# A change to a kernel

A Trainium2 kernel in raw Bass. Each change is traced through the code before it is run; then its result is given, and at the end why.

## The inputs

From the reference program:

~~~python
D_MODEL = 1024
BATCH = 1
SEQ = 256
DEPTH = 2
ATTN_HEAD_DIM = 64
ATTN_HEADS = D_MODEL // (2 * ATTN_HEAD_DIM)
ATTN_WIDTH = ATTN_HEADS * 2 * ATTN_HEAD_DIM
Q_BLOCK = 128
NUM_BUCKETS = 32
MAX_EXACT = NUM_BUCKETS // 2
MAX_DISTANCE = 128
SSD_D_INNER = 2 * D_MODEL
SSD_HEAD_DIM = 64
SSD_HEADS = SSD_D_INNER // SSD_HEAD_DIM
SSD_GROUPS = 4
SSD_D_STATE = 128
SSD_CONV = 4
SSD_CHUNK = 128
SSD_CONV_DIM = SSD_D_INNER + 2 * SSD_GROUPS * SSD_D_STATE
SSD_IN_DIM = 2 * SSD_D_INNER + 2 * SSD_GROUPS * SSD_D_STATE + SSD_HEADS
FFN_DIM = D_MODEL * 7 // 2
N_EXPERTS = 8
TOP_K = 2
NORM_EPS = 1e-6
kernel_name = "hybrid_diffattn_ssd_moe"
_drawn_inputs = setup_inputs
def setup_inputs(seed: int = 0) -> dict:
    key = jax.random.key(seed)
    ks = iter(jax.random.split(key, 40))
    n_even = (DEPTH + 1) // 2
    n_odd = DEPTH // 2
    def nrm(shape, scale):
        return jax.random.normal(next(ks), shape, jnp.float32) * scale
    def gain(shape):
        return 1.0 + nrm(shape, 0.02)
    dt0 = jnp.exp(jax.random.uniform(next(ks), (n_odd, SSD_HEADS), jnp.float32)
                  * (math.log(0.1) - math.log(0.001)) + math.log(0.001))
    dt_bias = dt0 + jnp.log(-jnp.expm1(-dt0))
    a_log = jnp.log(jax.random.uniform(next(ks), (n_odd, SSD_HEADS), jnp.float32, minval=1.0, maxval=16.0))
    return {
        "x": nrm((BATCH, SEQ, D_MODEL), 1.0),
        "rel_bias": nrm((NUM_BUCKETS, ATTN_HEADS), 0.5),
        "norm_mix": gain((DEPTH, D_MODEL)),
        "norm_ffn": gain((DEPTH, D_MODEL)),
        "attn_w_in": nrm((n_even, D_MODEL, 3 * ATTN_WIDTH), D_MODEL ** -0.5),
        "attn_q_gain": gain((n_even, ATTN_HEAD_DIM)),
        "attn_k_gain": gain((n_even, ATTN_HEAD_DIM)),
        "attn_lambda": nrm((n_even, 4, ATTN_HEAD_DIM), 0.1),
        "attn_subln": gain((n_even, 2 * ATTN_HEAD_DIM)),
        "attn_w_out": nrm((n_even, ATTN_WIDTH, D_MODEL), ATTN_WIDTH ** -0.5),
        "ffn_w_gate": nrm((n_even, D_MODEL, FFN_DIM), D_MODEL ** -0.5),
        "ffn_w_up": nrm((n_even, D_MODEL, FFN_DIM), D_MODEL ** -0.5),
        "ffn_w_down": nrm((n_even, FFN_DIM, D_MODEL), FFN_DIM ** -0.5),
        "ssd_w_in": nrm((n_odd, D_MODEL, SSD_IN_DIM), D_MODEL ** -0.5),
        "ssd_conv_w": nrm((n_odd, SSD_CONV, SSD_CONV_DIM), SSD_CONV ** -0.5),
        "ssd_conv_b": nrm((n_odd, SSD_CONV_DIM), 0.02),
        "ssd_dt_bias": dt_bias,
        "ssd_a_log": a_log,
        "ssd_d": gain((n_odd, SSD_HEADS)),
        "ssd_norm": gain((n_odd, SSD_D_INNER)),
        "ssd_w_out": nrm((n_odd, SSD_D_INNER, D_MODEL), SSD_D_INNER ** -0.5),
        "moe_router": nrm((n_odd, D_MODEL, N_EXPERTS), D_MODEL ** -0.5),
        "moe_w_gate": nrm((n_odd, N_EXPERTS, D_MODEL, FFN_DIM), D_MODEL ** -0.5),
        "moe_w_up": nrm((n_odd, N_EXPERTS, D_MODEL, FFN_DIM), D_MODEL ** -0.5),
        "moe_w_down": nrm((n_odd, N_EXPERTS, FFN_DIM, D_MODEL), FFN_DIM ** -0.5),
    }
def setup_inputs(seed=0):
    import zlib
    import numpy as np
    out = dict(_drawn_inputs(seed))
    spreads = {}
    factors = {}
    for name, (base, spread) in spreads.items():
        noise = np.random.default_rng([zlib.crc32(name.encode()), seed]).standard_normal(out[name].shape)
        drawn = base * np.exp(spread * noise) if base else spread * noise
        out[name] = __import__('jax').numpy.asarray(drawn.astype(out[name].dtype))
    for name, factor in factors.items():
        out[name] = (out[name] * factor).astype(out[name].dtype)
    return out
~~~

## The kernel

This version passes the check below. Parts that the changes do not touch are left out, as marked.

~~~python
import math
from contextlib import ExitStack
import numpy as np
import concourse.bass as bass
from concourse import mybir
F32 = mybir.dt.float32
F32R = mybir.dt.float32r
I32 = mybir.dt.int32
ALU = mybir.AluOpType
ACT = mybir.ActivationFunctionType
AX_X = mybir.AxisListType.X
P = 128
D = 1024
KD = D // P
T = 256
TT = T // P
HEADS = 8
HD = 64
# ... lines 19 to 23 left out
SH = 32
HPG = SH // GROUPS
# ... lines 26 to 32 left out
BUCKETS = 32
# ... lines 34 to 45 left out
NCONST = _at
NORM_MIX, NORM_FFN, CONV_B, SSD_NORM, SUBLN, Q_GAIN, K_GAIN = 0, 16, 32, 56, 72, 73, 74
ROWS_B = 75
NDIST = 2 * P + P - 1
def constants():
    c = np.zeros((P, NCONST), np.float32)
# ... lines 52 to 58 left out
    put("mean_hd", (i[:, None] // HD == i[None, :] // HD) / HD)
# ... lines 60 to 68 left out
    put("odd_even", i[:, None] % 2 == i[None, :] // HD)
# ... lines 70 to 73 left out
    exact = BUCKETS // 2
    large = exact + (np.log(np.maximum(n, 1).astype(np.float32) / np.float32(exact)) / np.float32(math.log(128 / exact))
                     * np.float32(BUCKETS - exact)).astype(np.int32)
    bucket = np.where(n < exact, n, np.minimum(large, BUCKETS - 1))
    hot = np.zeros((BUCKETS + 1, NDIST), np.float32)
    for j in range(NDIST):
        hot[BUCKETS if dist[j] < 0 else bucket[j], j] = 1.0
    return c, hot
# ... lines 82 to 86 left out
        self.eng, self.sem, self.n = eng, sem, 0
# ... lines 88 to 91 left out
class Banks:
# ... lines 93 to 100 left out
    def claim(self, pe, name):
        b, k = self.at[name][:2]
        if k:
            pe.wait_ge(self.free[b], k)
    def finish(self, ins, name):
        assert self.at[name][3] is None
        ins.then_inc(self.full[self.at[name][0]], 1)
    def ready(self, eng, name):
        b, _, k, tile = self.at[name]
        if tile:
            self.tile_end(eng, tile)
        else:
            eng.wait_ge(self.full[b], k + 1)
    def release(self, ins, name):
        ins.then_inc(self.free[self.at[name][0]], 1)
# ... lines 116 to 122 stand in the diff
QK_SCALE_AT = {7: 0, 11: 1, 16: 2, 19: 3}
QK_MEAN_BANK = [6, 6, 0, 2]
SCORES_AT = {12: 0, 13: 1, 14: 2, 15: 3, 20: 4, 21: 5, 22: 6, 23: 7}
WEIGHTS_AT = {at + 1: h for at, h in SCORES_AT.items()}
TURN_AT = {at + 2: h for at, h in SCORES_AT.items()}
V_AT = {20: 0, 24: 1}
VALUES_AT = {21: 0, 22: 1, 25: 2, 26: 3}
O_MEAN_AT = {at + 1: b for at, b in VALUES_AT.items()}
O_SCALE_AT = {at + 2: b for at, b in VALUES_AT.items()}
VALUES_BANK = [1, 7, 4, 5]
O_MEAN_BANK = [0, 0, 6, 6]
def dense_tiles():
    tiles = []
    for t in range(2):
        tiles += [("attn_q", t), ("attn_k", t)]
# ... lines 138 to 154 left out
def hybrid_trunk(nc, x, rel_bias, norm_mix, norm_ffn, attn_w_in, attn_q_gain, attn_k_gain, attn_lambda,
                 attn_subln, attn_w_out, ffn_w_gate, ffn_w_up, ffn_w_down, ssd_w_in, ssd_conv_w, ssd_conv_b,
                 ssd_dt_bias, ssd_a_log, ssd_d, ssd_norm, ssd_w_out, moe_router, moe_w_gate, moe_w_up,
                 moe_w_down, const, hot, out):
# ... lines 159 to 165 left out
    with ExitStack() as ctx:
        def sb(name, shape, dt=F32):
            return ctx.enter_context(nc.sbuf_tensor(name, shape, dt))
        def sem(name):
            return ctx.enter_context(nc.semaphore(name))
        cst = sb("cst", [P, NCONST])
        colA = sb("colA", [P, 96])
        colB = sb("colB", [P, 80])
        rows = sb("rows", [P, 2, P])
        dcol = sb("dcol", [P, 16])
        small = sb("small", [P, 64])
        rstd = sb("rstd", [P, T + TT])
        relb = sb("relb", [BUCKETS + 1, HEADS])
# ... lines 179 to 182 left out
        def act_parts(at, *shape):
            names = " ".join("abcd"[:len(shape)])
            at += SPLITS * 2 * QUARTER
            return split_mem[:, at:at + int(np.prod(shape))].rearrange(
                f"p ({names}) -> p {names}", **{"abcd"[i]: n for i, n in enumerate(shape)})
# ... lines 188 to 201 left out
        def carve(spec, region, at, end):
            got = []
            for shape in spec:
                n = int(np.prod(shape))
                v = region[:, at:at + n]
                if len(shape) > 1:
                    names = " ".join("abc"[:len(shape)])
                    v = v.rearrange(f"p ({names}) -> p {names}", **{"abc"[i]: s for i, s in enumerate(shape)})
# ... lines 210 to 214 left out
        qT, kT, V, oT, bias, A, L, lam_in, st, sqb, rq = carve(
            [(HEADS, T), (HEADS, T), (TT, D), (HEADS, T), (HEADS, T), (2, 384), (2, 2 * 384), (4 * HD,), (2, 16),
# ... lines 217 to 219 left out
        (xsT, BT, CT, xd, xw, Bn, cbm, stS, dec, eC, cvb, wdt, dtv, dta, da, acs, w0, alog, rg) = carve(
            [(16, T), (4, T), (4, T), (2, 2 * 512), (2, 512), (2, P), (2, 2 * P), (2, 512), (4, 512), (2, 512),
             (2, 512), (KD, SH), (TT, SH), (TT, SH), (TT, SH), (TT, SH), (SH,), (2, SH), (2, T)], *LAYER)
        zr = slot_mem(3).rearrange("p (b t) -> p b t", b=16)
        xr = slot_mem(3)[:, 2048:4096].rearrange("p (b n) -> p b n", b=4)
        xin = slot_mem(3)[:, 0:TT * D].rearrange("p (a b) -> p a b", a=TT)
        AT = slot_mem(3)[:, 0:HEADS * 384].rearrange("p (h n) -> p h n", h=HEADS)
        onehot, ubias = tables[0:BUCKETS + 1, 0:NDIST], tables[0:HEADS, 384:384 + NDIST]
# ... lines 228 to 236 left out
        next_weight, this_weight = small[0:SLOTS, 41:42], small[0:SLOTS, 42:43]
        next_rate, this_rate = small[0:SLOTS, 43:44], small[0:SLOTS, 44:45]
        squared = small[:, 46:48]
        dense_in_slot = [sum(1 for n in range(1, ND) if DENSE_SLOT[n % DENSE_RING] == s) for s in range(RING)]
        def weights_landed(eng, n, q):
# ... lines 242 to 244 left out
            elif q == 0:
# ... lines 246 to 251 left out
        def quarter(w, q):
            n = w.shape[1] // 4
            return w[:, n * q:n * (q + 1), :]
        def C(name, n=P):
            a, b = CONSTS[name]
            return cst[0:n, a:b]
# ... lines 258 to 341 left out
            eng.wait_ge(w_used, job * 4 * NE + (WQ + 4 * EXPERT[tile] + 4))
        def job_ready(eng, name, job):
            b = J.at[name][0]
            alone = [n for n, (bb, *_) in J.at.items() if bb == b and n[0] != "g"]
            eng.wait_ge(full[b], job * len(alone) + (FULL_BASE[b] + alone.index(name) + 1))
        def job_claim(eng, name, job):
            b, k = J.at[name][:2]
            eng.wait_ge(free[b], job * USES[b] + (BASE[b] + k))
        def job_released(eng, name, job):
            b, k = J.at[name][:2]
            eng.wait_ge(free[b], job * USES[b] + (BASE[b] + k + 1))
        def gather_ready(eng, half, job):
            b = 1 + 2 * half
            assert USES[3] == 1 and FULL_BASE[b]
            eng.wait_ge(full[b], job + FULL_BASE[b])
# ... lines 357 to 363 stand in the diff
        relb_set = sem("relb_set")
        sq_ready = sem("sq_ready")
        sum_ready = sem("sum_ready")
        in_ident, in_mix = sem("in_ident"), sem("in_mix")
        in_first = [sem(f"in_first{q}") for q in range(4)]
        qk_done = sem("qk_done")
        gate_silu_done, gate_scaled = sem("gate_silu_done"), sem("gate_scaled")
        wdt_ready = sem("wdt_ready")
        taps_done = sem("taps_done")
        router_ready, in_gain_row, rows_ready = sem("router_ready"), sem("in_gain_row"), sem("rows_ready")
        token_rate, rate_ready = sem("token_rate"), sem("rate_ready")
        rstd_ready = sem("rstd_ready")
        h_ready = sem("h_ready")
        qk_sq, qk_rstd = sem("qk_sq"), sem("qk_rstd")
        lam_dot, lam_exp, lam_ready = sem("lam_dot"), sem("lam_exp"), sem("lam_ready")
# ... lines 379 to 397 left out
        def cols(w, c0):
            return w[:, c0:c0 + 512].rearrange("(k p) n -> p k n", p=P)
# ... lines 400 to 411 left out
        def view(kind, s):
            by_rows = kind.endswith("out") or kind.endswith("down")
            return slot_mem(s).rearrange("p (k n) -> p k n", k=4 if by_rows else KD)
        def expert_source(kind, c, e):
            if kind == "down":
                w = moe_w_down.rearrange("o e (c k p) n -> (o e) c p k n", k=4, p=P)
                return w[bass.ds(e, 1), c].rearrange("a p k n -> (a p) k n")
            w = (moe_w_gate if kind == "gate" else moe_w_up).rearrange("o e (k p) n -> (o e) p k n", p=P)
            return w[bass.ds(e, 1), :, :, 512 * c:512 * (c + 1)].rearrange("a p k n -> (a p) k n")
        block = ctx.enter_context(nc.Block())
        def row_input(tile):
            kind, t = tile
            if kind == "ffn_down":
                return in2[0 if t < NC_F - 1 else 2], t
# ... lines 426 to 451 stand in the diff
                    continue
                if n >= DENSE_RING:
                    sp.wait_ge(w_lo, 4 * (n - DENSE_RING + 1))
                sp.dma_start(view(kind, slot), SOURCE[kind](t)).then_inc(landed[slot], 16)
            def job_tiles(e, job, first):
                for m, (kind, c) in enumerate(ET):
                    slot = EXPERT_SLOT[m % RING]
                    if not first or m >= RING:
                        sp.wait_ge(w_lo, job * 4 * NE + (WQ + 4 * (m - RING + 1)))
                    elif slot == 3:
                        B.ready(sp, ("y_ms", GROUPS - 1))
                    elif slot < 3:
                        sp.wait_ge(y_ready, GROUPS)
                    else:
                        sp.wait_ge(w_lo, 4 * (max(n for n in range(ND) if DENSE_SLOT[n % DENSE_RING] == slot) + 1))
                    sp.dma_start(view(kind, slot), expert_source(kind, c, e)).then_inc(landed[slot], 16)
            job_tiles(0, 0, True)
            with sp.Fori(1, E) as e:
                job_tiles(e, e, False)
            sp.wait_ge(flag_ready, 1)
            more = sp.value_load(flag[0:1, 0:1], min_val=0, max_val=1)
            with sp.If(more > 0):
                with sp.Fori(1, PASSES) as p:
                    with sp.Fori(0, E) as e:
# ... lines 476 to 481 stand in the diff
            pool.dma_start(bias[:, :, :],
                           bass.AP(scratch.tensor, 0, [[1, P], [512, HEADS], [1, T]])).then_inc(in_bias, 16)
            B.released(pool, ("attn_acc", 3))
            pool.dma_start(wdt[:, :, :], W_IN[:, 2 * DI + 2 * GROUPS * NSTATE:]
                           .rearrange("(k p) n -> p k n", p=P)).then_inc(in_dt, 16)
            pool.dma_start(alog[:, 0, :], ssd_a_log[0:1, :].broadcast_to([P, SH])).then_inc(in_dt, 16)
            pool.dma_start(alog[:, 1, :], ssd_dt_bias[0:1, :].broadcast_to([P, SH])).then_inc(in_dt, 16)
            pool.dma_start(router[:, :, :], moe_router[0].rearrange("(k p) n -> p k n", p=P)).then_inc(in_router, 16)
            pool.wait_ge(in_dt, 48)
            nc.gpsimd.tensor_tensor(wdt[:, :, :], wdt[:, :, :],
                                    colB[:, NORM_MIX + KD:NORM_MIX + 2 * KD].unsqueeze(2).broadcast_to([P, KD, SH]),
                                    ALU.mult).then_inc(wdt_ready, 1)
            pool.wait_ge(in_router, 16)
            nc.gpsimd.tensor_tensor(router[:, :, :], router[:, :, :],
                                    colB[:, NORM_FFN + KD:NORM_FFN + 2 * KD].unsqueeze(2).broadcast_to([P, KD, E]),
                                    ALU.mult).then_inc(router_ready, 1)
            for c in range(NC_F):
                for hf in range(2):
                    pool.wait_ge(gate_silu_done, 2 * c + hf + 1)
                    s_ = sg[:, 2 * (c % 2) + hf, :].rearrange("p (a t) -> p a t", a=2)
                    nc.gpsimd.tensor_tensor(s_, s_, rstd[:, 0:T].unsqueeze(1).broadcast_to([P, 2, T]),
                                            ALU.mult).then_inc(gate_scaled, 1)
            pool.wait_ge(w0_ready, 1)
            for g in range(GROUPS):
# ... lines 506 to 508 left out
                nc.gpsimd.tensor_tensor(xw[:, g % 2, :].rearrange("p (h d) -> p h d", d=HD),
                                        xd[:, g % 2, 0:512].rearrange("p (h d) -> p h d", d=HD),
                                        w0[:, g * HPG:(g + 1) * HPG].unsqueeze(2).broadcast_to([P, HPG, HD]),
                                        ALU.mult).then_inc(xw_ready, 1)
                for half in range(2):
                    B.released(pool, ("ab", g, half, 1))
                    nc.gpsimd.tensor_tensor(eC[:, half, :].rearrange("p (h l) -> p h l", l=P),
                                            eC[:, half, :].rearrange("p (h l) -> p h l", l=P),
                                            CT[:, g, P:T].unsqueeze(1).broadcast_to([P, 4, P]),
# ... lines 518 to 522 left out
            pool.dma_start(gain_row, norm_ffn[1:2, :].broadcast_to([P, D])).then_inc(in_gain_row, 16)
# ... lines 524 to 554 left out
                pool.wait_ge(summed, 16 * (E + 1))
                pool.wait_ge(in_hrow, 16 * E)
        @block.tensor
        def _(pe):
            def mm(o, lhsT, rhs, start, stop, shared=False):
                return nc.tensor.matmul(o, lhsT, rhs, start=start, stop=stop, skip_group_check=shared)
            def parts(tile, q, k):
                n = 4 * DENSE[tile] + q
                pe.wait_ge(w_lo, n + 1)
                wd = 1024 if tile[0].endswith("out") or tile[0].endswith("down") else 512
                return [wsplit[:, n % SPLITS, part, k * wd:(k + 1) * wd] for part in range(2)]
            def three(o, w, a, start, stop, shared=True):
                (w_h, w_l), (a_h, a_l) = w, a
                mm(o, w_h, a_h, start, False, shared)
                mm(o, w_h, a_l, False, False, shared)
# ... lines 570 to 583 stand in the diff
                                                   xin[:, tt, (2 * i + j) * P:(2 * i + j + 1) * P], C("ident"))
                B.finish(last, ("x", i))
            def mean_of_sum(n):
                b = B.at["ms", n][0]
                B.claim(pe, ("ms", n))
                pe.wait_ge(in_const, 16)
                pe.wait_ge(sum_ready, n + 1)
                mm(bank[b][:, 0:T], C("mean_d"), sqT[:, 0, :], True, True)
                for tt in range(TT):
                    last = mm(bank[b][:, T + tt:T + tt + 1], sqT[:, 0, tt * P:(tt + 1) * P], C("mean_d")[:, 0:1],
                              True, True)
                B.finish(last, ("ms", n))
            def keep_busy(b, products, width=512, moving=cst):
# ... lines 597 to 606 stand in the diff
                    w = parts(tile, q, j)
                    k = 2 * q + j
                    for m in range(4):
                        last = three(bank[banks[m // 2]][:, (m % 2) * T:(m % 2 + 1) * T],
                                     [p[:, m * P:(m + 1) * P] for p in w], [h2[:, part, k, :] for part in range(2)],
                                     k == 0 and m % 2 == 0, k == KD - 1 and m % 2 == 1)
                last.then_inc(w_used, 1)
            def down(acc, tile, first, last_tile, between=None):
                if acc == "attn_acc":
                    act = in2[2 * tile[1]]
                else:
                    act, n = row_input(tile)
                    if tile == ("ffn_down", NC_F - 1):
                        B.claim(pe, ("conv", 0))
                        keep_busy(4, 2)
                    pe.wait_ge(in_lo, n + 1)
                for q in range(4):
# ... lines 624 to 630 left out
                    for m in range(KD):
# ... lines 632 to 634 left out
                        last = three(bank[b][:, (m % 2) * T:(m % 2 + 1) * T], [p[:, m * P:(m + 1) * P] for p in w],
                                     [act[:, part, q, :] for part in range(2)],
# ... lines 637 to 640 left out
            def attention(at):
                if at == ROWS_AT:
                    pe.wait_ge(in_const, 16)
                    pe.wait_ge(in_rows, 16 * N_ROWS)
                    for name in ("rowsB", "rowsA", "dcol", "ubias"):
                        B.claim(pe, name)
                    B.finish(nc.tensor.transpose(bank[4][:, 0:ROWS_B], rows[0:ROWS_B, 1, :],
                                                 cst[0:ROWS_B, 0:ROWS_B]), "rowsB")
                    B.finish(nc.tensor.transpose(bank[5][:, 0:96], rows[0:96, 0, :], cst[0:96, 0:96]), "rowsA")
                    pe.wait_ge(in_misc, 16 * N_MISC)
                    pe.wait_ge(relb_set, 2)
                    B.finish(mm(bank[6][:, 0:16], C("odd_even", SH), small[0:SH, 0:16], True, True), "dcol")
                    B.finish(mm(bank[7][0:HEADS, 0:NDIST], relb[:, :], onehot[:, :], True, True), "ubias")
                if at == MEAN_AT:
# ... lines 655 to 661 left out
                if at in SCORES_AT:
                    h = SCORES_AT[at]
                    pe.wait_ge(qk_done, 4 if h < 4 else 8)
                    for m in range(2):
                        B.claim(pe, ("s", h, m))
                        q, k = qT[HD * m:HD * (m + 1), h, :], kT[HD * m:HD * (m + 1), h, :]
# ... lines 668 to 693 left out
            for t in range(6):
                tile = DT[t]
                for q in range(4):
# ... lines 697 to 702 left out
                    else:
                        for j in range(2):
                            w = parts(tile, q, j)
                            k = 2 * q + j
                            for tt in range(TT):
                                a_h, a_l = (h2[:, part, k, tt * P:(tt + 1) * P] for part in range(2))
# ... lines 709 to 727 left out
            def step_products():
# ... lines 729 to 732 left out
                for tt in range(TT):
                    for k in range(KD):
                        last = mm(bank[1][:, tt * P:(tt + 1) * P], xT[:, k, tt * P:(tt + 1) * P],
                                  wdt[:, k, :].unsqueeze(1).broadcast_to([P, P // SH, SH]), k == 0, k == KD - 1)
                B.finish(last, "dt")
            def decay_products():
                B.claim(pe, "acs")
                pe.wait_ge(da_ready, 1)
                for c in range(TT):
                    mm(bank[2][:, c * SH:(c + 1) * SH], C("upto"), da[:, c, :], True, True)
                B.finish(mm(bank[2][:, 64:64 + SH], C("ones"), da[:, 0, :], True, True), "acs")
# ... lines 744 to 757 left out
            for t, tile in enumerate(CONV_TILES[:-1]):
                banks = (4 + (2 * t) % 4, 5 + (2 * t) % 4)
                for hf in range(2):
                    B.claim(pe, ("conv", 2 * t + hf))
                for q in range(4):
# ... lines 763 to 768 left out
                    project(tile, banks, q, 2 if t == 0 else None)
            for tile, g in CORE_AT.items():
# ... lines 771 to 779 left out
                for half in range(2):
                    for c in range(TT):
                        B.claim(pe, ("ab", g, half, c))
                        for q in range(4):
                            h = g * HPG + 4 * half + q
                            last = mm(bank[4 + 2 * half + c][:, q * P:(q + 1) * P],
                                      da[:, c, h:h + 1].broadcast_to([P, P]), C("upto"), True, True)
# ... lines 787 to 791 left out
                for half in range(2):
# ... lines 793 to 795 left out
                    for q in range(4):
                        o = bank[1 + half][HD * (q % 2):HD * (q % 2 + 1), (q // 2) * T:(q // 2 + 1) * T]
                        ch = (4 * half + q) * HD
                        mm(o[:, 0:P], xd[:, g % 2, ch:ch + HD], dec[:, 2 * half, q * P:(q + 1) * P], True, True)
                        mm(o[:, P:T], xd[:, g % 2, 512 + ch:512 + ch + HD], dec[:, 2 * half + 1, q * P:(q + 1) * P],
                           True, False)
                        last = mm(o[:, P:T], stS[:, g % 2, ch:ch + HD], eC[:, half, q * P:(q + 1) * P], False, True)
# ... lines 803 to 823 left out
            for b in range(4):
                B.released(pe, ("ssd_acc", b))
                for k in (2 * b, 2 * b + 1):
                    for tt in range(TT):
                        last = mm(bank[4][:, tt * P:(tt + 1) * P], xT[:, k, tt * P:(tt + 1) * P],
                                  router[:, k, :].unsqueeze(1).broadcast_to([P, P // E, E]),
# ... lines 830 to 844 left out
            keep_busy(3, 2, T)
# ... lines 846 to 866 left out
            def turn_rows(job):
                pe.wait_ge(in_hrow, job * 16 + 16)
                for half in range(2):
                    b = 1 + 2 * half
                    for q in range(4):
                        d = 4 * half + q
                        last = nc.tensor.transpose(bank[b][:, q * SLOTS:(q + 1) * SLOTS],
                                                   hrow[0:SLOTS, d * P:(d + 1) * P], cst[0:SLOTS, 0:SLOTS])
                    last.then_inc(full[b], 1)
            def job_body(job, first=False):
                def split_products(tile, act, o, first, last_one, between=None):
                    m = EXPERT[tile]
                    for q in range(4):
# ... lines 880 to 883 left out
                        for j in range(2):
                            w_h, w_l = (wsplit[:, buf, part, j * 512:(j + 1) * 512] for part in range(2))
# ... lines 886 to 889 left out
                def projected(kind, c, b, between=None):
                    if kind == "gate":
                        job_claim(pe, ("g", c), job)
                    split_products((kind, c), lambda q, j, part: hTg_full[:, part, 2 * q + j, :],
                                   lambda j: bank[b][:, :],
                                   lambda q, j: q == 0 and j == 0, lambda q, j: q == 3 and j == 1, between)
                def down_chunk(c, between=None):
# ... lines 897 to 899 left out
                    split_products(("down", c), lambda q, j, part: ehidT_full[:, c % 2, part, q, :],
                                   lambda j: bank[4 + j][:, :],
                                   lambda q, j: c == 0 and q == 0, lambda q, j: c == NC_F - 1 and q == 3, between)
                def turn_hidden(c):
                    job_claim(pe, ("hidT", c), job)
                    pe.wait_ge(hid_ready, job * NC_F + (c + 1))
                    for j in range(4):
                        last = nc.tensor.transpose(bank[6][:, j * SLOTS:(j + 1) * SLOTS], ehid[0:SLOTS, j * P:(j + 1) * P],
                                                   cst[0:SLOTS, 0:SLOTS])
# ... lines 909 to 933 left out
                        job_claim(pe, ("gather", 1), job)
                        turn_rows(job)
                down_chunk(NC_F - 2, finish_hidden)
                down_chunk(NC_F - 1)
            job_body(0, True)
            with pe.Fori(1, E) as job:
                job_body(job)
            pe.wait_ge(flag_ready, 1)
            more = pe.value_load(flag[0:1, 0:1], min_val=0, max_val=1)
            with pe.If(more > 0):
                with pe.Fori(E, JOBS) as job:
                    job_body(job)
        @block.scalar
        def _(act):
# ... lines 948 to 954 stand in the diff
            SUMMED = ("x", "attn_acc", "ffn_acc", "ssd_acc")
            GAIN_AT = (NORM_MIX, NORM_FFN, NORM_MIX + KD, NORM_FFN + KD)
            def raw_hi(n, b):
                B.released(act, (SUMMED[n], b))
                for k in (2 * b, 2 * b + 1):
                    last = fn(h2[:, 0, k, :], xT[:, k, :], ACT.Identity, scale=colB[:, GAIN_AT[n] + k:GAIN_AT[n] + k + 1])
                last.then_inc(h_hi, 1)
            def squares(n):
                for b in range(4):
                    B.released(act, (SUMMED[n], b))
                    fn(sqT[:, 2 * b:2 * b + 2, :], xT[:, 2 * b:2 * b + 2, :], ACT.Square).then_inc(sq_ready, 1)
            def token_rms(n, width):
                b = B.at["ms", n][0]
                B.ready(act, ("ms", n))
                act.wait_ge(in_const, 16)
# ... lines 970 to 972 left out
            def split(n, q):
# ... lines 974 to 981 left out
                nc.scalar.copy(wsplit[:, i % SPLITS, 0, :].rearrange("p (k n) -> p k n", n=w.shape[2]),
                               quarter(w, q)).then_inc(w_hi, 1)
            def input_hi(tile, src):
                nc.scalar.copy(row_input(tile)[0][:, 0], src).then_inc(in_hi, 1)
# ... lines 986 to 1051 left out
            def conv_first_tap(t, halves):
                for i in halves:
# ... lines 1054 to 1056 left out
                    for j in range(2):
                        blk = conv_block(i) + j
                        last = fn(cvb[:, i % 2, j * T:(j + 1) * T], xr[:, i % 4, j * T:(j + 1) * T], ACT.Identity,
                                  bias=colB[:, CONV_B + blk:CONV_B + blk + 1], scale=colA[:, 72 + blk:73 + blk])
# ... lines 1061 to 1111 left out
            def constant_columns():
                for name, dest, src in (("rowsB", colB[:, 16:ROWS_B], bank[4][:, 16:ROWS_B]),
# ... lines 1114 to 1117 left out
                    B.release(nc.scalar.copy(dest, src), name)
# ... lines 1119 to 1125 left out
            for n, (kind, t) in enumerate(DT):
# ... lines 1127 to 1216 left out
                if n == 0:
                    act.wait_ge(lam_dot, 2)
                    fn(small[:, 22:24], small[:, 20:22], ACT.Exp).then_inc(lam_exp, 1)
# ... lines 1220 to 1249 left out
            def gathered_first():
                for half in range(2):
                    gather_ready(act, half, 0)
                    for q in range(4):
                        d = 4 * half + q
                        last = fn(hTg[:, 0, d, :], bank[1 + 2 * half][:, q * SLOTS:(q + 1) * SLOTS], ACT.Identity,
                                  scale=colB[:, NORM_FFN + KD + d:NORM_FFN + KD + d + 1])
# ... lines 1257 to 1274 left out
            def job_body(job, first=False):
                def split(tile):
                    w = expert_landed(act, tile, job)
                    for q in range(4):
# ... lines 1279 to 1286 left out
                        nc.scalar.copy(wsplit[:, EXPERT_BUFFER[n % SPLITS], 0, :].rearrange("p (k n) -> p k n", n=w.shape[2]),
# ... lines 1288 to 1297 left out
                for tile in ET:
# ... lines 1299 to 1305 left out
                    if tile == ("gate", 0):
                        if first:
# ... lines 1308 to 1310 left out
                            nc.scalar.copy(small[:, 32:33], small[:, 24:25]).then_inc(y_ready_e, 2)
# ... lines 1312 to 1323 left out
        def _(dve):
# ... lines 1325 to 1329 left out
            def take_x(i):
                B.ready(dve, ("x", i))
                B.release(V_.tensor_copy(xT[:, 2 * i:2 * i + 2, :], bank[4 + i][:, :]), ("x", i))
            def bias_and_skip_tables():
                dve.wait_ge(in_const, 16)
                dve.wait_ge(in_misc, 16 * N_MISC)
                V_.memset(relb[BUCKETS:BUCKETS + 1, :], MASKED).then_inc(relb_set, 1)
                ts_(small[0:SH, 0:16], C("pair_of", SH), small[0:SH, 16:17], None, ALU.mult).then_inc(relb_set, 1)
            def lam_products():
                dve.wait_ge(in_lam, 16)
                for j in range(2):
                    V_.tensor_tensor_reduce(lam_in[:, 2 * j * HD:(2 * j + 1) * HD], lam_in[:, 2 * j * HD:(2 * j + 1) * HD],
                                            lam_in[:, (2 * j + 1) * HD:(2 * j + 2) * HD], 1.0, 0.0, ALU.mult, ALU.add,
                                            small[:, 20 + j:21 + j]).then_inc(lam_dot, 1)
                B.released(dve, "rowsB")
                link(ts_(small[:, 25:26], colB[:, Q_GAIN:Q_GAIN + 1], HD ** -0.5, None, ALU.mult))
                link(ts_(small[:, 26:27], colB[:, SUBLN:SUBLN + 1], 1.0 - LAMBDA_INIT, None, ALU.mult))
            def per_token(out, src):
                return tt_(out, src, rstd[:, 0:T].unsqueeze(1).broadcast_to([P, 2, T]), ALU.mult)
# ... lines 1349 to 1356 left out
            GAIN_AT = (NORM_MIX, NORM_FFN, NORM_MIX + KD)
# ... lines 1358 to 1373 left out
            def split(n, q):
# ... lines 1375 to 1381 left out
                hi, lo = (wsplit[:, i % SPLITS, part, :].rearrange("p (k n) -> p k n", n=w.shape[2])
                          for part in range(2))
                tt_(lo, quarter(w, q), hi.bitcast(F32), ALU.subtract).then_inc(w_lo, 1)
            def input_lo(tile, src):
                place, i = row_input(tile)
                dve.wait_ge(in_hi, i + 1)
                tt_(place[:, 1], src, place[:, 0].bitcast(F32), ALU.subtract).then_inc(in_lo, 1)
            def lam():
                dve.wait_ge(lam_exp, 1)
                link(tt_(small[:, 24:25], small[:, 23:24], small[:, 22:23], ALU.subtract))
                ts_(small[:, 24:25], small[:, 24:25], -LAMBDA_INIT, None, ALU.add).then_inc(lam_ready, 1)
# ... lines 1393 to 1413 left out
            def scale_values(b):
# ... lines 1415 to 1417 left out
                B.release(stt(out=oT[:, pair, :], in0=bank[VALUES_BANK[b]][:, :].rearrange("p (a t) -> p a t", a=2),
                              scalar=small[:, 26:27], in1=qT[:, pair, :], op0=ALU.mult, op1=ALU.mult), ("o", b))
                B.released(dve, ("o", b))
                V_.tensor_copy(small[:, 31:32], small[:, 24:25]).then_inc(o_ready, 1)
            def attention(at):
                if at in O_SCALE_AT and O_SCALE_AT[at] == 0:
                    scale_values(0)
                if at in WEIGHTS_AT:
# ... lines 1426 to 1431 left out
                    link(ts_(s[:, 12:14], s[:, 10:12], small[:, 24:25], None, ALU.mult))
# ... lines 1433 to 1442 left out
                if at in RAW_SCALE_AT:
                    t = RAW_SCALE_AT[at]
                    dve.wait_ge(rstd_ready, 1)
                    for hf in range(2):
# ... lines 1447 to 1449 left out
                        src = two(bank[2 * (t % 2) + hf][:, :])
                        rate = rstd[:, 0:T].unsqueeze(1).broadcast_to([P, 2, T])
                        if t % 2 == 0:
                            src, rate = (v.rearrange("p a (b t) -> p a b t", b=TT) for v in (src, rate))
                        B.release(tt_(out, src, rate, ALU.mult), ("qk", i))
                if at in QK_SCALE_AT:
                    t = QK_SCALE_AT[at]
                    dest, gain = (kT, colB[:, K_GAIN:K_GAIN + 1]) if t % 2 else (qT, small[:, 25:26])
# ... lines 1458 to 1486 left out
            def step_sizes():
# ... lines 1488 to 1490 left out
                for c in range(TT):
                    last = stt(out=dtv[:, c, :], in0=bank[1][:, c * P:c * P + SH], scalar=rstd[:, T + c:T + c + 1],
# ... lines 1493 to 1497 left out
            def decays():
# ... lines 1499 to 1501 left out
                stt(out=da[:, :, :], in0=dtv[:, :, :], scalar=-1.0,
                    in1=alog[:, 0, :].unsqueeze(1).broadcast_to([P, TT, SH]), op0=ALU.mult,
                    op1=ALU.mult).then_inc(da_ready, 1)
            def decay_sums():
                B.ready(dve, "acs")
                link(V_.tensor_copy(acs[:, :, :], bank[2][:, 0:TT * SH].rearrange("p (c h) -> p c h", c=TT)))
                link(tt_(w0, bank[2][:, 64:64 + SH], acs[:, 0, :], ALU.subtract))
                B.release(V_.tensor_copy(small[:, 30:31], small[:, 24:25]), "acs")
                V_.tensor_copy(small[:, 31:32], small[:, 24:25]).then_inc(w0_arg, 1)
# ... lines 1511 to 1528 left out
            def core_inputs(g):
                for c in range(TT):
# ... lines 1531 to 1533 left out
                    B.release(tt_(xd[:, g % 2, c * 512:(c + 1) * 512].rearrange("p (h d) -> p h d", d=HD),
                                  bank[B.at["xn", g, c][0]][:, :].rearrange("p (h d) -> p h d", d=HD),
                                  dtv[:, c, g * HPG:(g + 1) * HPG].unsqueeze(2).broadcast_to([P, HPG, HD]), ALU.mult),
                              ("xn", g, c))
                    if c == 0:
# ... lines 1539 to 1541 left out
                        tt_(cbm[:, g % 2, :].rearrange("p (c l) -> p c l", l=P),
                            bank[6][:, 0:T].rearrange("p (c l) -> p c l", l=P),
                            C("upto").unsqueeze(1).broadcast_to([P, TT, P]), ALU.mult).then_inc(cbm_ready, 1)
                        B.release(V_.tensor_copy(Bn[:, g % 2, :], bank[6][:, T:T + P]), ("cb", g))
            def core(g):
# ... lines 1547 to 1561 left out
                for half in range(2):
                    for c in range(TT):
                        dve.wait_ge(dec_ready, 4 * g + 2 * half + c + 1)
                        o = dec[:, 2 * half + c, :].rearrange("p (h l) -> p h l", l=P)
                        tt_(o, o, cbm[:, g % 2, c * P:(c + 1) * P].unsqueeze(1).broadcast_to([P, 4, P]),
# ... lines 1567 to 1586 left out
                        ALU.mult).then_inc(gated, 1)
            def sum_gated(groups):
                for g in groups:
                    dve.wait_ge(y_sq, g + 1)
                    link(tt_(zr[:, 4 * g:4 * g + 2, :], zr[:, 4 * g:4 * g + 2, :], zr[:, 4 * g + 2:4 * g + 4, :], ALU.add))
                    tt_(zr[:, 4 * g, :], zr[:, 4 * g, :], zr[:, 4 * g + 1, :], ALU.add).then_inc(y_sum, 1)
            def ssd_norm(g):
                dve.wait_ge(y_rstd, g + 1)
                for b in range(4):
                    blk = 4 * g + b
                    last = stt(out=xsT[:, blk, :], in0=xsT[:, blk, :],
                               scalar=colB[:, SSD_NORM + blk:SSD_NORM + blk + 1], in1=rg[:, g % 2, :],
                               op0=ALU.mult, op1=ALU.mult)
                last.then_inc(y_ready, 1)
            def y_lo(g):
# ... lines 1602 to 1614 stand in the diff
                if before == ("ssd_c", 0):
                    decay_sums()
                if n in SPLIT_LAST:
                    attention(4 * n)
                    split(n, 2)
                else:
# ... lines 1621 to 1627 stand in the diff
                    for b in range(3):
                        residual(acc, b)
                    raw_lo(DENSE_NORM[before], 0)
                    residual(acc, 3)
                    raw_lo(DENSE_NORM[before], 1)
                if before[0] == "ffn_gate" and before[1]:
                    gate_scale(before[1])
                if before[0] == "ffn_up" and before[1]:
                    hidden(before[1])
                if before == ("ffn_gate", 1):
                    hidden_lo(0)
                if before[0] == "ffn_down" and before[1] < NC_F - 2:
                    hidden_lo(before[1] + 1)
                if before == ("ssd_z", 3):
                    scale_z(3)
                if before in CORE_AT:
                    skip(CORE_AT[before])
                if before in CONV_TILES[1:-1]:
                    i = CONV_TILES.index(before)
                    conv_scale(2 * i)
                    conv_scale(2 * i + 1)
                if (kind, t) in CORE_AT:
                    core_inputs(CORE_AT[kind, t])
                if before in CONV_TILES[1:-1]:
                    conv_taps(2 * i)
                if before == ("ssd_out", 0):
                    sum_gated([3])
                if before in (("attn_out", 1), ("ffn_down", NC_F - 1)):
                    raw_lo(DENSE_NORM[before], 2)
                scores(4 * n + 1)
                if n in SPLIT_LAST:
                    attention(4 * n + 1)
# ... lines 1660 to 1665 stand in the diff
                if before == ("ssd_z", 0):
                    conv_taps(11)
                if before == ("ssd_z", 1):
                    gate([0])
                if before == ("ssd_z", 2):
                    ssd_norm(0)
                if before == ("ssd_z", 3):
                    ssd_norm(1)
                if before == ("ssd_out", 0):
                    ssd_norm(2)
                if before == ("ssd_out", 1):
                    ssd_norm(3)
                if n not in SPLIT_LAST:
                    attention(4 * n + 1)
# ... lines 1680 to 1738 left out
            def first_lo(q):
                w = expert_landed(dve, ET[0], 0)
                dve.wait_ge(w_hi, WQ + q + 1)
                hi, lo = (wsplit[:, EXPERT_BUFFER[q], part, :].rearrange("p (k n) -> p k n", n=w.shape[2])
                          for part in range(2))
# ... lines 1744 to 1750 left out
            tt_(lower, order.unsqueeze(1).broadcast_to([P, E, E]), order.unsqueeze(2).broadcast_to([P, E, E]), ALU.is_gt)
# ... lines 1752 to 1759 left out
            each = lg_.unsqueeze(2).broadcast_to([P, TT, E, E])
            other = lg_.unsqueeze(3).broadcast_to([P, TT, E, E])
# ... lines 1762 to 1764 left out
            link(tt_(equal, equal, lower.unsqueeze(1).broadcast_to([P, TT, E, E]), ALU.mult))
# ... lines 1766 to 1769 left out
            token = C("token").unsqueeze(2).broadcast_to([P, TT, E])
# ... lines 1771 to 1784 left out
            link(tt_(rest, bank[2][:, 2 * E:3 * E].unsqueeze(1).broadcast_to([P, TT, E]), rest, ALU.mult))
# ... lines 1786 to 1815 left out
            def combined_weights():
                tt_(comb, oh1, w1.unsqueeze(2).broadcast_to([P, TT, E]), ALU.mult)
                link(tt_(tmp, oh2, w2.unsqueeze(2).broadcast_to([P, TT, E]), ALU.mult))
# ... lines 1819 to 1825 left out
            def gathered_first():
                for half in range(2):
# ... lines 1828 to 1830 left out
                    for q in range(4):
                        d = 4 * half + q
                        last = stt(out=hTg[:, 1, d, :], in0=bank[b][:, q * SLOTS:(q + 1) * SLOTS],
                                   scalar=colB[:, NORM_FFN + KD + d:NORM_FFN + KD + d + 1],
                                   in1=hTg[:, 0, d, :].bitcast(F32), op0=ALU.mult, op1=ALU.subtract)
                    last.then_inc(free[b], 1)
            def first_list():
# ... lines 1838 to 1842 left out
                V_.tensor_copy(small[:, 31:32], small[:, 24:25]).then_inc(list_ready, 1)
# ... lines 1844 to 1859 left out
            def next_list(job):
# ... lines 1861 to 1867 left out
                V_.tensor_copy(small[:, 31:32], small[:, 24:25]).then_inc(list_ready, 1)
            def job_body(job, first=False):
                def split(tile):
                    w = expert_landed(dve, tile, job)
                    for q in range(4):
# ... lines 1873 to 1882 left out
                        hi, lo = (wsplit[:, EXPERT_BUFFER[n % SPLITS], part, :].rearrange("p (k n) -> p k n", n=w.shape[2])
                                  for part in range(2))
# ... lines 1885 to 1903 left out
                for tile in ET:
# ... lines 1905 to 1923 left out
                    elif kind == "down" and c < NC_F - 1:
# ... lines 1925 to 1943 left out
INPUTS = ["x", "rel_bias", "norm_mix", "norm_ffn", "attn_w_in", "attn_q_gain", "attn_k_gain", "attn_lambda",
          "attn_subln", "attn_w_out", "ffn_w_gate", "ffn_w_up", "ffn_w_down", "ssd_w_in", "ssd_conv_w",
          "ssd_conv_b", "ssd_dt_bias", "ssd_a_log", "ssd_d", "ssd_norm", "ssd_w_out", "moe_router",
          "moe_w_gate", "moe_w_up", "moe_w_down"]
def kernel(**inputs):
# ... lines 1949 to 1951 left out
    const, hot = constants()
    arrays = {name: np.ascontiguousarray(inputs[name]) for name in INPUTS}
    arrays["const"], arrays["hot"] = const, hot
    args = [nc.dram_tensor(name, a.shape, mybir.dt.from_np(a.dtype), kind="ExternalInput").ap()
# ... lines 1956 to 1960 left out
~~~

## The check

Each version is built for the chip and then run in the instruction-level simulator with its race detector on. The run must end, and the outputs must be finite and agree with the reference within bounds. A version can fail by a data race, a semaphore race, a deadlock, NaN or inf, wrong values, a read of memory that it has not written, or a refusal by the build. The simulator fills memory that was never written with NaN and refuses most reads of bytes that still belong to an earlier tile.

## Change 1, to the kernel above

~~~diff
--- before.py
+++ after.py
@@ -116,7 +116,7 @@
     def released(self, eng, name):
         b, k = self.at[name][:2]
         eng.wait_ge(self.free[b], k + 1)
-ROWS_AT, MEAN_AT = 1, 3
+ROWS_AT, MEAN_AT = 3, 4
 RAW_SCALE_AT = {4 * t + 4: t for t in range(4)}
 SQUARES_AT = {4 * t + 5: t for t in range(4)}
 QK_MEAN_AT = {4 * t + 6: t for t in range(4)}
@@ -357,7 +357,8 @@
         landed = [sem(f"landed{s}") for s in range(RING)]
         h_hi, h_lo = sem("h_hi"), sem("h_lo")
         in_hi, in_lo = sem("in_hi"), sem("in_lo")
-        in_x, in_const, in_rows, in_misc, in_lam = (sem(n) for n in ("in_x", "in_const", "in_rows", "in_misc", "in_lam"))
+        in_x = [sem(f"in_x{i}") for i in range(4)]
+        in_const, in_rows, in_misc, in_lam = (sem(n) for n in ("in_const", "in_rows", "in_misc", "in_lam"))
         in_bias, in_scratch, in_dt, in_router = sem("in_bias"), sem("in_scratch"), sem("in_dt"), sem("in_router")
         dve_step, act_step = sem("dve_step"), sem("act_step")
         ones_set = sem("ones_set")
@@ -426,26 +427,12 @@
             return in2[t % 3], NC_F + t
         @block.sync
         def _(sp):
-            sp.dma_start(xin[:, :, :], x[0].rearrange("(a p) n -> p a n", p=P)).then_inc(in_x, 16)
             for q in range(4):
+                sp.dma_start(xin[:, :, 2 * P * q:2 * P * (q + 1)],
+                             x[0].rearrange("(a p) n -> p a n", p=P)[:, :, 2 * P * q:2 * P * (q + 1)]).then_inc(in_x[q], 16)
                 sp.dma_start(quarter(view("attn_q", DENSE_SLOT[0]), q), quarter(SOURCE["attn_q"](0), q))\
                     .then_inc(in_first[q], 16)
-                if q == 1:
-                    sp.dma_start(cst[:, P:NCONST], const[:, P:NCONST]).then_inc(in_const, 16)
-            for src, part, r0, c0 in (
-                    (norm_ffn.rearrange("i (b p) -> (i b) p", p=P), 1, NORM_FFN, 0),
-                    (ssd_conv_b[0].rearrange("(b p) -> b p", p=P), 1, CONV_B, 0),
-                    (ssd_norm[0].rearrange("(b p) -> b p", p=P), 1, SSD_NORM, 0),
-                    (attn_subln, 1, SUBLN, 0),
-                    (attn_q_gain, 1, Q_GAIN, 0), (attn_q_gain, 1, Q_GAIN, HD),
-                    (attn_k_gain, 1, K_GAIN, 0), (attn_k_gain, 1, K_GAIN, HD),
-                    (ssd_conv_w[0].rearrange("j (b p) -> (j b) p", p=P), 0, 0, 0)):
-                n, wd = src.shape
-                sp.dma_start(rows[r0:r0 + n, part, c0:c0 + wd], src).then_inc(in_rows, 16)
-            sp.dma_start(small[0:SH, 16:17], ssd_d[0].rearrange("(n a) -> n a", a=1)).then_inc(in_misc, 16)
-            sp.dma_start(relb[0:BUCKETS, :], rel_bias).then_inc(in_misc, 16)
-            sp.dma_start(onehot[:, :], hot).then_inc(in_misc, 16)
-            sp.dma_start(lam_in, attn_lambda.rearrange("o a d -> o (a d)").broadcast_to([P, 4 * HD])).then_inc(in_lam, 16)
+            sp.dma_start(cst[:, P:NCONST], const[:, P:NCONST]).then_inc(in_const, 16)
             for n, (kind, t) in enumerate(DT):
                 slot = DENSE_SLOT[n % DENSE_RING]
                 if n == 0:
@@ -476,6 +463,21 @@
                         job_tiles(e, p * E + e, False)
         @block.gpsimd
         def _(pool):
+            pool.dma_start(rows[0:16, 1, :], norm_mix.rearrange("i (b p) -> (i b) p", p=P)).then_inc(in_mix, 16)
+            for src, part, r0, c0 in (
+                    (norm_ffn.rearrange("i (b p) -> (i b) p", p=P), 1, NORM_FFN, 0),
+                    (ssd_conv_b[0].rearrange("(b p) -> b p", p=P), 1, CONV_B, 0),
+                    (ssd_norm[0].rearrange("(b p) -> b p", p=P), 1, SSD_NORM, 0),
+                    (attn_subln, 1, SUBLN, 0),
+                    (attn_q_gain, 1, Q_GAIN, 0), (attn_q_gain, 1, Q_GAIN, HD),
+                    (attn_k_gain, 1, K_GAIN, 0), (attn_k_gain, 1, K_GAIN, HD),
+                    (ssd_conv_w[0].rearrange("j (b p) -> (j b) p", p=P), 0, 0, 0)):
+                n, wd = src.shape
+                pool.dma_start(rows[r0:r0 + n, part, c0:c0 + wd], src).then_inc(in_rows, 16)
+            pool.dma_start(small[0:SH, 16:17], ssd_d[0].rearrange("(n a) -> n a", a=1)).then_inc(in_misc, 16)
+            pool.dma_start(relb[0:BUCKETS, :], rel_bias).then_inc(in_misc, 16)
+            pool.dma_start(onehot[:, :], hot).then_inc(in_misc, 16)
+            pool.dma_start(lam_in, attn_lambda.rearrange("o a d -> o (a d)").broadcast_to([P, 4 * HD])).then_inc(in_lam, 16)
             B.released(pool, "ubias")
             pool.dma_start(scratch[:, 0:NDIST], ubias[:, :]).then_inc(in_scratch, 16)
             pool.wait_ge(in_scratch, 16)
@@ -570,14 +572,14 @@
                 return mm(o, w_l, a_h, False, stop, shared)
             ones = sqT.rearrange("p k t -> p (k t)")
             pe.wait_ge(ones_set, 1)
-            for _ in range(3):
+            for _ in range(1):
                 mm(bank[3][:, :], ones[:, 0:P], ones[:, 0:512], True, True)
             pe.wait_ge(in_ident, 16)
             pe.wait_ge(in_mix, 16)
             B.finish(nc.tensor.transpose(bank[2][:, 0:16], rows[0:16, 1, :], cst[0:16, 0:16]), "mix")
-            pe.wait_ge(in_x, 16)
-            for i in range(4):
+            def turn_x(i):
                 B.claim(pe, ("x", i))
+                pe.wait_ge(in_x[i], 16)
                 for j in range(2):
                     for tt in range(TT):
                         last = nc.tensor.transpose(bank[4 + i][:, j * T + tt * P:j * T + (tt + 1) * P],
@@ -597,10 +599,13 @@
                 for _ in range(products):
                     mm(bank[b][:, 0:width], C("ident"), moving[:, 0:width], True, True)
             def project(tile, banks, q, fresh=None):
+                if fresh == 0 and q == 0:
+                    turn_x(0)
+                    keep_busy(banks[0], 6, P, xin[:, 0, :])
+                if fresh == 0 and q < 3:
+                    turn_x(q + 1)
                 if fresh and q == 0:
                     keep_busy(banks[0], 2)
-                if fresh == 0 and q == 0:
-                    keep_busy(banks[0], 3, 512, xin[:, 0, :])
                 if fresh is not None:
                     pe.wait_ge(h_lo, 4 * fresh + q + 1)
                 for j in range(2):
@@ -948,7 +953,6 @@
             chain = Chain(act, act_step)
             fn = nc.scalar.activation
             act.dma_start(cst[:, 0:P], const[:, 0:P]).then_inc(in_ident, 16)
-            act.dma_start(rows[0:16, 1, :], norm_mix.rearrange("i (b p) -> (i b) p", p=P)).then_inc(in_mix, 16)
             def logs_and_exps():
                 nc.scalar.preload_act_table_set("natural_log_exp_and_others")
             logs_and_exps()
@@ -1602,13 +1606,12 @@
                 input_lo(("ssd_out", g), xsT[:, 4 * g:4 * g + 4, :])
             SPLIT_LAST = (3, 4, 5, 6)
             take_x(0)
-            take_x(1)
             raw_lo(0, 0)
             split(0, 0)
-            take_x(2)
-            take_x(3)
+            take_x(1)
             raw_lo(0, 1)
             split(0, 1)
+            take_x(2)
             for n, (kind, t) in enumerate(DT):
                 before = DT[n - 1]
                 scores(4 * n)
@@ -1621,7 +1624,7 @@
                     split(n, 2)
                     attention(4 * n)
                 if n == 0:
-                    bias_and_skip_tables()
+                    take_x(3)
                     raw_lo(0, 2)
                 if before in (("attn_out", 1), ("ffn_down", NC_F - 1)):
                     acc = "attn_acc" if before[0] == "attn_out" else "ffn_acc"
@@ -1660,6 +1663,7 @@
                 split(n, 3)
                 if n == 0:
                     raw_lo(0, 3)
+                    bias_and_skip_tables()
                     sum_squares(0)
                 if before in (("attn_out", 1), ("ffn_down", NC_F - 1)):
                     raw_lo(DENSE_NORM[before], 3)
~~~

### Trace

1. The hunks in order.
   - `ROWS_AT, MEAN_AT` go from 1, 3 to 3, 4.
   - `in_x` becomes four semaphores.
   - Sync loads `xin` in four column pieces, interleaved with the `attn_q` quarters; `const` follows all four, and the small loads leave this queue.
   - Pool issues `norm_mix` and the small loads into `rows`, `small`, `relb`, `onehot` and `lam_in`.
   - PE warms bank 3 once, and the transpose loop becomes `turn_x(i)` on banks 4 to 7.
   - `project` calls `turn_x` and a 128-wide `keep_busy`.
   - ACT loses the `norm_mix` load.
   - DVE spreads its `take_x` calls and moves `bias_and_skip_tables`.

2. Input pieces. Piece q fills `xin[:, :, 256q:256(q+1)]` for both token halves and raises `in_x[q]` by 16. `turn_x(i)` waits `in_x[i]` at 16 and reads columns `(2*i+j)*P`. For i=0 these are 0..255, for i=1 256..511, for i=3 768..1023. Each transpose therefore reads only the piece it waited for. Each semaphore has one DMA, so 16 means fully landed; the Trainium skill's DMA page says only the full count means that. The identity is covered by the earlier `in_ident` wait. The printed lines show no other user of the old `in_x`.

3. The filler. `keep_busy(banks[0], 6, P, xin[:, 0, :])` reads `xin[:, 0, 0:128]`, all inside piece 0, after `turn_x(0)` waited for it. The old filler read 512 columns and would have needed piece 1; the width is now 128, so no unlanded column is touched. It writes columns 0..127 of the projection's bank. Does filler data leak into the projection? In `project` the first product there has `k == 0 and m % 2 == 0` as start, which clears the bank's written bits; later products overwrite or add properly. This is the same engine in order, so there is no leak.

4. PE against DVE at the start.
   - PE at q=0 does x0, filler, x1, then waits `h_lo` 1. DVE does `take_x(0)`, `raw_lo(0,0)`, `split(0,0)`, `take_x(1)`. PE's x1 precedes its `h_lo` wait, so `take_x(1)` is satisfiable.
   - PE at q=1 does x2, then waits `h_lo` 2 and `w_lo` 2. DVE has `raw_lo(0,1)` and `split(0,1)` before `take_x(2)`. x2 needs only project q=0 finished, that is `h_lo` 1 and `w_lo` 1, both given.
   - PE at q=2 does x3, then waits `h_lo` 3. DVE does `take_x(2)`, `split(0,2)`, `take_x(3)`, `raw_lo(0,2)`. x3 needs project q=1, whose inputs DVE gave earlier.
   - PE at q=3 needs `h_lo` 4 and `w_lo` 4, from `raw_lo(0,3)` and `split(0,3)`.
   Between PE and DVE there is no cycle.

5. ACT joins this chain. `raw_hi(0,b)` waits for the release of x b. Could ACT run `raw_hi(0,1)` before the high half of `split(0,0)`? Then ACT would wait for `take_x(1)`, and DVE, inside `split(0,0)`, would wait for ACT. The opening calls on ACT are among the left-out lines. An interleaved order `raw_hi(0,0)`, split 0, `raw_hi(0,1)`, split 1 closes the chain. The old DVE order took x0 and x1 first, so it tolerated either. This stays open on the printed lines.

6. `ROWS_AT` = 3. At at=3 PE claims banks 4 to 7 for `rowsB`, `rowsA`, `dcol`, `ubias`. x3 was put into bank 7 at q=2, so all four x uses precede at=3 on PE. At the old value 1, rows would have come before x2 and x3 and broken the claim counts, so the move is needed. PE also waits `relb_set` 2, raised by `bias_and_skip_tables`, which now follows `raw_lo(0,3)`. DVE reaches that point with needs only on PE through x3 and on ACT's first four splits and high halves; none needs at=3, unless ACT copies the constant columns before its fourth split, which the printed lines do not show.

7. `rowsB` and DVE. `lam_products` waits for `rowsB` released, and its call site is not printed. Called after `bias_and_skip_tables`, it is safe: PE gets to at=3 with what DVE has already given. The ACT `lam_dot` wait sits in the n=0 trip and depends on the same chain.

8. `MEAN_AT` = 4. PE's mean now falls in tile 1's first quarter and waits `sum_ready` 1, from `sum_squares(0)` in the DVE n=0 trip. DVE's first reader is `RAW_SCALE_AT` at 4, which runs after `split(1, 2)` in trip n=1 (1 is not in `SPLIT_LAST`) and waits `rstd_ready`. `w_lo` for tile 1 quarter 0 is count 5, given before that split. So PE reaches at=4 without `rstd`. Does ACT's `token_rms(0)` come before its high half of tile 1 quarter 0? If so, and if PE's mean follows that quarter, a cycle arises; the site and `("ms", 0)`'s bank are left out. Raw products go into banks 0 to 3, and nothing printed places the mean there.

9. Moved small loads. The sums are unchanged: the printed tuple has 9 row loads on `in_rows`, three loads on `in_misc`, one on `in_lam`, one on `in_mix`. PE waits `16 * N_ROWS` and `16 * N_MISC`, totals independent of order and queue. `norm_mix` writes `rows[0:16, 1]`, whose first reader is the "mix" transpose behind `in_mix`; the others write rows from 16 up in part 1, and part 0. The `rowsB` transpose reads all 75 rows, and PE waited both semaphores. All are plain fp32 copies, legal from Pool. Pool's first wait, `B.released(pool, "ubias")`, now stands after the issues, so the loads cannot be held behind the result that depends on them.

10. Constants. `in_const` is issued after the four quarters on sync, with no wait before it. PE waits it at at=3, `mean_of_sum` waits it again, and DVE waits it in `bias_and_skip_tables`. Nothing printed reads `cst` past column P earlier. `relb` row 32 is set by DVE and rows 0..31 by DMA, which are disjoint; `small` column 16 is read after `in_misc`.

11. Reuse of memory. The single warm-up product reads `sqT` after `ones_set`. `squares` overwrites `sqT` only after x releases, which follow PE's transposes, which follow the warm-up on the same in-order engine. Issue order for PE matmuls is completion order by the Trainium skill's TensorE page. `xin` is last read by `turn_x(3)` at q=2, before anything that needs the finished first tile.

12. Weighing. No data race, unwritten read or wrong index turns up. The remaining risk is a deadlock through ACT's unseen order in steps 5, 6 and 8; no printed line makes it certain. The riskiest new access is the filler and transpose reading a partly loaded `xin`, closed by `pe.wait_ge(in_x[i], 16)`. The forecast is a pass, with a hang as the main alternative.

Verdict before the run: it passes the check (chance of passing: 69 in 100).

### Result

The version passed the check. It also gave the right result on a Trainium2 chip.

## Why change 1 passed

A near version deadlocked:

~~~text
DeadlockException: Deadlock detected!
simulate(): machine quiescent with 14 timeline(s) still parked — deadlock:
  Core 0: PE waits for DVE, DVE waits for PE.
  The program has branches, so an instruction said to be still to come may never run.
  Core 0: PE is stuck at I-948 (EventSemaphore, just before kernel.py:562): h_lo (Sem127) is 2 and must be >= 3. DVE I-10491 (TensorScalarPtr, kernel.py:1367) would add 1, but comes 2 instructions after I-10488, where DVE is stuck; 9 more instructions would add to it.
  Core 0: DVE is stuck at I-10488 (TensorCopy, 
~~~

From that version to this one:

~~~diff
--- before.py
+++ after.py
@@ -117,5 +117,5 @@
         b, k = self.at[name][:2]
         eng.wait_ge(self.free[b], k + 1)
-ROWS_AT, MEAN_AT = 3, 3
+ROWS_AT, MEAN_AT = 3, 4
 RAW_SCALE_AT = {4 * t + 4: t for t in range(4)}
 SQUARES_AT = {4 * t + 5: t for t in range(4)}
@@ -600,9 +600,10 @@
                     mm(bank[b][:, 0:width], C("ident"), moving[:, 0:width], True, True)
             def project(tile, banks, q, fresh=None):
-                if fresh == 0:
-                    turn_x(q)
-                    if q == 0:
-                        keep_busy(banks[0], 12, P, xin[:, 0, :])
-                elif fresh and q == 0:
+                if fresh == 0 and q == 0:
+                    turn_x(0)
+                    keep_busy(banks[0], 6, P, xin[:, 0, :])
+                if fresh == 0 and q < 3:
+                    turn_x(q + 1)
+                if fresh and q == 0:
                     keep_busy(banks[0], 2)
                 if fresh is not None:
~~~

The tight place is the new interleaving of transposes with the first projection. DVE runs `take_x(3)` before `raw_lo(0, 2)`, while PE at q=2 waits for `h_lo` to reach 3 inside `project`. So `turn_x(3)` must be issued before that wait. `if fresh == 0 and q < 3:` with `turn_x(q + 1)` does this: x0 and x1 come before the wait for 1, x2 before the wait for 2, x3 before the wait for 3. DVE can then finish `take_x(3)` and give the third count.

The near version called `turn_x(q)`, one piece later, so x3 came only at q=3. Its message matches: PE is stuck with `h_lo` at 2, needing 3; DVE is stuck at a TensorCopy, I-10488, with the next increment, I-10491, behind it. The message is cut off before the wait of that copy is named, but in the printed DVE order the copy just before `raw_lo(0, 2)` is that of `take_x(3)`. PE waits for `raw_lo(0, 2)`, and DVE waits for a transpose that PE would issue after that wait.

The rule comes from the code's waits and program order, and the message confirms the cycle. The near diff also moves `MEAN_AT` from 3 to 4, but PE stopped at a wait inside the q=2 projection; the effect of that move alone is not run.

The trace in hindsight. The forecast was right. Step 4 decided it: "PE at q=2 does x3, then waits `h_lo` 3", set against DVE's `take_x(3)` before `raw_lo(0,2)`. The near version breaks exactly that order. 

Steps 5, 6, 7 and 8 rested partly on left-out lines: ACT's opening order, its constant copies, the call site of `lam_products`, and the place and bank of the mean. Step 6's remark that the old value 1 would put rows "before x2 and x3" also depends on where `attention` is called within the q loop, which is not printed. The pass settles the hang doubts of steps 5 to 8 for this version. The named riskiest access, a partly loaded `xin`, is closed by `pe.wait_ge(in_x[i], 16)`, but the tighter risk was step 4's cycle.

To carry over. When a producer's transposes are moved inside a loop that also waits on the consumer, list both engines' orders for each trip and check that every piece the consumer takes before its next increment is issued before the producer's wait for that increment.
